# A change to a kernel

A Trainium2 kernel in raw Bass. Each change is traced through the code before it is run; then its result is given, and at the end why.

## The inputs

From the reference program:

~~~python
D_MODEL = 1024
BATCH = 1
SEQ = 256
DEPTH = 2
LRU_WIDTH = D_MODEL // 2
LRU_HEADS = 8
LRU_HEAD_DIM = LRU_WIDTH // LRU_HEADS
CONV_WIDTH = 4
LRU_C = 8.0
RWKV_WIDTH = D_MODEL // 2
RWKV_HEAD_DIM = 64
RWKV_HEADS = RWKV_WIDTH // RWKV_HEAD_DIM
DECAY_LORA = 64
AAA_LORA = 64
GATE_LORA = 128
RWKV_IN = 3 * RWKV_WIDTH + DECAY_LORA + AAA_LORA + GATE_LORA
EVEN_IN = 2 * LRU_WIDTH + RWKV_IN
GN_EPS = 64e-5
DIFF_HEAD_DIM = 64
DIFF_HEADS = D_MODEL // (2 * DIFF_HEAD_DIM)
DIFF_V_DIM = 2 * DIFF_HEAD_DIM
QKV_DIM = 2 * DIFF_HEADS * 2 * DIFF_HEAD_DIM + DIFF_HEADS * DIFF_V_DIM
ROPE_DIM = DIFF_HEAD_DIM // 4
ROPE_THETA = 500000.0
Q_BLOCK = 128
FFN_DIM = 2816
N_EXPERTS = 8
TOP_K = 2
EXPERT_DIM = 3584
RMS_EPS = 1e-6
F32 = jnp.float32
GRID_W = 64
CTX_LEN = 256
QBLK = 128
ROPE_THETA_2 = 10000.0
EPS = 1e-6
POOL_GROUPS = 4
POOL_CH = 64
POOL_DIM = POOL_GROUPS * POOL_CH
POOL_WINDOWS = (2, 4, 8, 16)
HEAD_DIM = 64
GQA_HEADS = 12
GQA_KV_HEADS = 4
MLA_HEADS = 8
MLA_V = 64
def setup_inputs(seed=0):
    out = dict(first_inputs(seed))
    for name, value in second_inputs(seed + 1).items():
        if name != "x":
            out[name + "_2"] = value
    return out
def setup_inputs(seed=0):
    import zlib
    import numpy as np
    out = dict(_drawn_inputs(seed))
    spreads = {}
    factors = {'e_gate_a_b': 8.0,
     'e_gate_x_b': 8.0,
     'e_k_k': 4.963,
     'e_k_a': 2.825,
     'e_gn_w': 3.714,
     'e_gn_b': 3.824,
     'o_k_norm': 3.162,
     'o_lambda_q1': 2.693,
     'o_subln': 3.998,
     'ctx_2': 3.295,
     'l0_ada_b_2': 4.057,
     'l0_norm_mix_2': 5.975,
     'l0_norm_ffn_2': 2.684,
     'l0_pool_scale_2': 5.824,
     'l0_q_gain_2': 8.0,
     'l0_k_gain_2': 8.0,
     'l1_ada_b_2': 4.533,
     'l1_norm_mix_2': 8.0,
     'l1_norm_ffn_2': 2.964,
     'l1_mla_q_a_gain_2': 8.0,
     'l1_mla_kv_a_gain_2': 8.0,
     'l1_mla_w_uq_2': 4.619,
     'l1_mla_q_gain_2': 8.0,
     'l1_mla_k_gain_2': 8.0,
     'l1_na_q_gain_2': 8.0,
     'l1_na_k_gain_2': 8.0,
     'l1_na_rpb_2': 40.765}
    for name, (base, spread) in spreads.items():
        noise = np.random.default_rng([zlib.crc32(name.encode()), seed]).standard_normal(out[name].shape)
        drawn = base * np.exp(spread * noise) if base else spread * noise
        out[name] = jnp.asarray(drawn.astype(out[name].dtype))
    for name, factor in factors.items():
        out[name] = (out[name] * factor).astype(out[name].dtype)
    return out
~~~

## The kernel

This version passes the check below. Parts that the changes do not touch are left out, as marked.

~~~python
import math
import numpy as np
import concourse.bass as bass
from concourse import mybir
from contextlib import ExitStack
P = 128
D = 1024
KD = D // P
T = 256
NT = T // P
F_FFN = 2816
N_EXP = 8
# ... lines 13 to 48 left out
CAP = P
# ... lines 50 to 77 left out
def program(nc, x_in, ctx_in, pos_in, pack_in, const_in, band_in, bias_in, stream_in, out):
# ... lines 79 to 85 left out
    MUL, ADD, SUB, MAX, MIN = ALU.mult, ALU.add, ALU.subtract, ALU.max, ALU.min
    ctx = ExitStack()
    with ctx:
# ... lines 89 to 110 left out
        psum = ctx.enter_context(nc.psum_tensor("psum", [P, 8, 512], f32))
        sems = {}
        def sem(name):
            if name not in sems:
                sems[name] = ctx.enter_context(nc.semaphore(name))
            return sems[name]
# ... lines 117 to 128 left out
        def vec(name, i=0, n=1):
            o = PACK[name][0] + i
            return pack[:, o:o + n]
# ... lines 132 to 145 left out
        O_XN, O_HT, O_W = 0, 2048, 6144
# ... lines 147 to 149 left out
        def step(eng, ins, name):
            ins.then_inc(sem(name), 1)
            counts[name] = counts.get(name, 0) + 1
            eng.wait_ge(sem(name), counts[name])
# ... lines 154 to 179 left out
        def tokens_root_act(act, n):
            act.wait_ge(sem("x_squares"), squares[0])
            act.activation(inv_rms[:, 0:n], ss[:, 0:n], ACT.Sqrt, scale=1.0 / D, bias=eps_col).then_inc(sem("rms_out"), 1)
# ... lines 183 to 191 left out
        def norm_dve(dve, k, src, gain, shift, off, meanwhile=None, summed=False, xn=xn, rstd_ctx=None, bank=0, rooted=False, shared=False):
# ... lines 193 to 198 left out
                step(dve, dve.tensor_copy(rstd_ctx, rstd[:, NT:2 * NT]), "dve_step")
# ... lines 200 to 234 left out
        def first_low_dve(dve, gain, hi, lo):
            for half in range(2):
                dve.wait_ge(sem("x_hi"), half + 1)
                for c in range(4 * half, 4 * half + 4):
                    ins = dve.scalar_tensor_tensor(lo[:, c, :], chunk_ps(c), gain(c), hi[:, c, :].bitcast(f32), MUL, SUB)
                ins.then_inc(sem("x_lo"), 1)
            dve.sem_inc(sem("norm_half"), 1)
            dve.sem_inc(sem("norm_hT"), 1)
# ... lines 243 to 288 left out
        def idle_pe(pe, n, bank=7, cols=512):
            for _ in range(n):
                pe.matmul(psum[:, bank, 0:cols], ident, cst("mask4")[:, 0:cols], start=True, stop=True)
# ... lines 292 to 303 left out
        x_hi, x_lo = [parts(o, 2048, "p (k t) -> p k t", k=KD) for o in (0, 27648)]
# ... lines 305 to 314 left out
        def gate_up_pe(pe, f, at, i, rest=None):
# ... lines 316 to 320 left out
            for part in range(2):
                for k in range(KD):
# ... lines 323 to 325 left out
                    if rest and part == 0 and k == KD // 2:
                        pe.wait_ge(sem("x_lo"), rest)
                    pe.matmul(dst, hi, f["x_hi"][:, k, :], start=(k == 0), stop=False)
                    pe.matmul(dst, hi, f["x_lo"][:, k, :], start=False, stop=False)
                    ins = pe.matmul(dst, lo, f["x_hi"][:, k, :], start=False, stop=(k == KD - 1))
# ... lines 331 to 338 left out
                    dst = psum[:, f["bank"] - 2 * tiles + 2 * j + hf, :]
# ... lines 340 to 347 left out
        def blocks_pe(pe, f, ph, t0, b0, nb, spread, rest=None):
            def gu(i, it=0, rest=None):
                gate_up_pe(pe, f, place(ph, t0, b0, i, it), i, rest)
# ... lines 351 to 353 left out
            gu(0, 0, rest)
# ... lines 355 to 400 left out
        def split_dve(dve, f, at, i, first=0, end=3):
            r, turn, blk = at
            for part in range(first, end):
                o = part * D
                hi, lo = [w[:, (i + turn_by) % 2, o:o + D] if part < 2 else d[:, i % 4, :]
                          for w, d, turn_by in ((w_hi, d_hi, 0), (w_lo, d_lo, f["lo_turn"]))]
                dve.wait_ge(sem(f["name"] + "_w_hi"), blk * 3 + (part + 1))
                ins = dve.tensor_tensor(lo, slot_of[r][:, o:o + D], hi.bitcast(f32), SUB)
                if part == 1:
                    ins.then_inc(sem(f["name"] + "_w_lo"), 1)
                elif part == 2:
                    ins.then_inc(f["used"][r], 1)
        def hidden_dve(dve, f, at, i):
# ... lines 414 to 420 left out
            dve.tensor_tensor(f["h_lo"][:, b, :], f["h"][:, b, :], f["h_hi"][:, b, :].bitcast(f32), SUB)\
               .then_inc(sem(s + "_h"), 1)
        def blocks_dve(dve, f, ph, t0, b0, nb, spread):
            def at(i, it=0):
                return place(ph, t0, b0, i, it)
            def stage(i, it=0):
                hidden_dve(dve, f, at(i, it), i)
                if i + 2 < nb:
                    split_dve(dve, f, at(i + 2, it), i + 2)
# ... lines 430 to 439 left out
        swiglu = blocks("ffn", T, 4, O_W, w_ready, w_used, x_hi, x_lo)
        def ffn_at(name, q, i):
            return place(FIRST[name] % RING, FIRST[name] // RING, q * NB_FFN, i, 0)
        def ffn_pe(pe, q, name, spread=None, f=swiglu, rest=None):
            n0 = FIRST[name]
            pe.wait_ge(sem("x_lo"), q + (2 if q else 1))
            blocks_pe(pe, f, n0 % RING, n0 // RING, q * NB_FFN, NB_FFN, spread, rest)
        def first_ffn_act(act, gain):
            own, nxt = ffn_at("e_ffn", 0, 0), ffn_at("e_ffn", 0, 1)
            act.activation(eps_root, eps_col, ACT.Sqrt)
            for j, cols in ((0, slice(0, 1)), (1, slice(1, 2 * NT))):
# ... lines 451 to 456 left out
                act.activation(inv_rms[:, cols], ss[:, cols], ACT.Sqrt, scale=1.0 / D, bias=eps_col)\
                   .then_inc(sem("rms_out"), 1)
                if j == 0:
                    split_act(act, swiglu, own, 0, 0, 1)
            split_act(act, swiglu, own, 0, 1, 2)
            rows_hi_act(act, 1, gain, x_hi, "x_hi")
# ... lines 463 to 470 stand in the diff
                if ready:
                    act.wait_ge(sem(("norm_half", "norm_hT")[half]), ready)
                act.activation(f["x_hi"][:, ks, :], hT[:, ks, T * cond:T * cond + T], ACT.Copy).then_inc(sem("x_hi"), 1)
        def ffn_x_lo_dve(dve, f, q, cond):
            for half in range(2):
                ks = slice(4 * half, 4 * half + 4)
                dve.wait_ge(sem("x_hi"), 2 * q + half + 1)
                ins = dve.tensor_tensor(f["x_lo"][:, ks, :], hT[:, ks, T * cond:T * cond + T],
                                        f["x_hi"][:, ks, :].bitcast(f32), SUB)
# ... lines 480 to 487 stand in the diff
                meanwhile()
            blocks_dve(dve, f, n0 % RING, n0 // RING, q * NB_FFN, NB_FFN, spread)
# ... lines 490 to 526 left out
        def split_out(name, lhs, hi, lo, xh, xl, piece0):
            whi, wlo = [parts(o, 7 * D, "p (k n) -> p k n", k=7) for o in (hi, lo)]
            x_hi, x_lo = [parts(o, 2048, "p (k t) -> p k t", k=KD) for o in (xh, xl)]
            return {"n0": FIRST[name], "lhs": lhs, "hi": whi, "lo": wlo, "xh": x_hi, "xl": x_lo, "piece0": piece0}
# ... lines 531 to 543 left out
        def out_split_dve(dve, f, meanwhile):
            for i, s in enumerate(OUT_STEPS):
                dve.wait_ge(sem("piece_hi"), f["piece0"] + i + 1)
                if s in X_HALF:
                    ins = dve.tensor_tensor(f["xl"][:, X_HALF[s], :], f["lhs"][:, X_HALF[s], 0:T],
                                            f["xh"][:, X_HALF[s], :].bitcast(f32), SUB)
                else:
                    ins = dve.tensor_tensor(f["lo"][:, s - 1, :], out_weights(f, s), f["hi"][:, s - 1, :].bitcast(f32), SUB)
# ... lines 552 to 554 left out
        def out_split_pe(pe, f, spread=None, between={}):
# ... lines 556 to 577 left out
            for j in range(NT):
                for hf in range(2):
                    for k in range(BY_BANK, KD):
                        if (j, hf, k) in between:
                            between[j, hf, k]()
# ... lines 583 to 600 left out
                step(dve, dve.tensor_tensor(tmp[:, cols], src, scale_row[:, cols], MUL), "dve_step")
# ... lines 602 to 605 left out
                step(dve, dve.tensor_tensor(tmp, src, scale_row, MUL), "dve_step")
                src = tmp
            step(dve, dve.tensor_tensor(dst[:, j, :], dst[:, j, :], src, ADD), "dve_step")
# ... lines 609 to 621 left out
        def ada_act(act):
            act.wait_ge(sem("head_in"), 32)
            act.activation(scT, vec("cond", 0, 16), ACT.Silu).then_inc(sem("small_act"), 1)
# ... lines 625 to 649 left out
        def ada_rows_dve(dve):
            slot_used(dve, ada_slot(0, ADA_SLOTS - 1))
            dve.wait_ge(sem("ada_rows"), 1)
            step(dve, dve.tensor_tensor(ada_rows[0], ada_rows[0], psum[:, 6, 0:COLS], ADD), "ada_rows")
# ... lines 654 to 664 left out
                step(dve, dve.tensor_reduce(dst, parts_ps, AX.X, ADD), "dve_step")
            step(dve, dve.tensor_tensor(mod[l], mod[l], b, ADD), "dve_step")
# ... lines 667 to 671 left out
                    step(dve, dve.scalar_tensor_tensor(geff[:, o:o + 8], sc, 1.0, g, ADD, MUL), "dve_step")
# ... lines 673 to 713 left out
        def e_x_dve(dve):
            for half in range(2):
                ks = slice(4 * half, 4 * half + 4)
# ... lines 717 to 727 left out
        def e_steps_dve(dve, i0, i1):
            for i in range(i0, i1):
                src, hi, lo = e_step(i)
                dve.wait_ge(sem("piece_hi"), 2 + i + 1)
                dve.tensor_tensor(lo, src, hi.bitcast(f32), SUB).then_inc(sem("piece_lo"), 1)
# ... lines 733 to 894 left out
        def lru_gelu_act(act):
            act.wait_ge(sem("pool_out"), 1)
            act.activation(gelu, gelu, ACT.Sigmoid, scale=2.0 * math.sqrt(2.0 / math.pi)).then_inc(sem("lru_act"), 1)
# ... lines 898 to 954 left out
        def rwkv_in_act(act):
# ... lines 956 to 976 left out
            act.activation(t4, t4, ACT.Exp, scale=-1.0).then_inc(sem("rw_act"), 1)
# ... lines 978 to 1313 left out
        def piece_dve(dve, f, i):
            src, hi, lo = piece(f, i)
            dve.wait_ge(sem("piece_hi"), f["piece0"] + i + 1)
            dve.tensor_tensor(lo, src, hi.bitcast(f32), SUB).then_inc(sem("piece_lo"), 1)
# ... lines 1318 to 1364 left out
            step(dve, dve.tensor_tensor(sq, v, v, MUL), "dve_step")
            step(dve, dve.tensor_reduce(ssq, sq, AX.X, ADD), "dve_step")
            rstd = inverse_root_dve(dve, ssq, width)
            step(dve, dve.tensor_tensor(v, v, rstd.unsqueeze(2).to_broadcast([P, groups, width]), MUL), "dve_step")
            if gain is not None:
                step(dve, dve.tensor_tensor(v, v, gain.unsqueeze(1).to_broadcast([P, groups, width]), MUL), "dve_step")
        def rope_dve(dve, x1, x2, cos, sin, tmp, shape):
            a, b = tmp
            step(dve, dve.tensor_tensor(a, x1, sin, MUL), "dve_step")
            step(dve, dve.tensor_tensor(b, x2, sin, MUL), "dve_step")
            step(dve, dve.tensor_tensor(x1, x1, cos, MUL), "dve_step")
            step(dve, dve.tensor_tensor(x2, x2, cos, MUL), "dve_step")
            step(dve, dve.tensor_tensor(x1, x1, b, SUB), "dve_step")
            step(dve, dve.tensor_tensor(x2, x2, a, ADD), "dve_step")
# ... lines 1379 to 1490 left out
        def diff_act(act):
# ... lines 1492 to 1498 left out
            act.activation(dQT, psum[:, 0:4, :].rearrange("p b (c t) -> p (b c) t", c=2), ACT.Copy)\
               .then_inc(sem("q_fm"), 1)
            act.wait_ge(sem("heads_tr"), 2)
            act.activation(dKT[:, 4:8, :], psum[:, 6:8, :].rearrange("p b (c t) -> p (b c) t", c=2), ACT.Copy)\
               .then_inc(sem("q_fm"), 1)
            def exps(n):
# ... lines 1505 to 1508 left out
                for i in range(2):
                    ins = act.activation(dP[:, u, i, 0:w], psum[:, b + i, 0:w], ACT.Exp, bias=d_mx[:, b + i:b + i + 1],
                                         scale=0.125, accum_out=d_rs[:, b + i:b + i + 1])
# ... lines 1512 to 1541 left out
        def diff_pe(pe):
# ... lines 1543 to 1552 left out
            pe.wait_ge(sem("q_fm"), 2)
# ... lines 1554 to 1613 left out
        xe = ar(6144, KD * CAP, "p (k s) -> p k s", k=KD)
# ... lines 1615 to 1622 left out
        before = tables[:, 0:P]
# ... lines 1624 to 1628 left out
        xe_hi, xe_lo = [parts(27648 + D * i, D, "p (k s) -> p k s", k=KD) for i in range(2)]
# ... lines 1630 to 1635 left out
        PAIRS = NB_EXP // 2
# ... lines 1637 to 1661 left out
        def moe_at(v, p):
            return 2 * (p % 2), v * G_EXP + p // 2, v * PAIRS + p
# ... lines 1664 to 1673 left out
        def moe_gather_pe(pe, v):
            pe.wait_ge(sem("moe_pick"), v + 1)
            for half in range(2):
# ... lines 1677 to 1679 left out
                ins.then_inc(sem("moe_gather"), 1)
        def moe_gate_up_pe(pe, at, first=False):
            r, turn, pair = at
            for k in range(KD):
                if first and k % 4 == 0:
                    pe.wait_ge(sem("moe_xe"), k // 4 + 1)
# ... lines 1686 to 1746 left out
        def route_tables_dve(dve):
# ... lines 1748 to 1753 left out
            S(dve.tensor_tensor(router, router, vec("o_ln_ffn", 0, 8).unsqueeze(2).to_broadcast([P, KD, N_EXP]), MUL))
# ... lines 1755 to 1758 left out
        def route_act(act):
# ... lines 1760 to 1764 left out
            act.activation(inv_rms[:, 0:1], ss[:, 0:1], ACT.Sqrt, scale=1.0 / D, bias=eps_col).then_inc(sem("rms_out"), 1)
# ... lines 1766 to 1768 left out
            step(act, act.activation(root_bias, ss[:, 1:2], ACT.Identity, scale=1.0 / D, bias=eps_col), "act_step")
            slot_used(act, FIRST["o_out"] + 2)
            moe_split_act(act, moe_at(0, 0), 0, 0, 1, False)
# ... lines 1772 to 1776 left out
            act.activation(inv_rms[:, 1:2], ss_rest, ACT.Sqrt, scale=1.0 / D, bias=root_bias).then_inc(sem("rms_out"), 1)
# ... lines 1778 to 1798 left out
        def route_dve(dve):
# ... lines 1800 to 1820 left out
            moe_split_lo(dve, moe_at(0, 0), 0, 0, 1)
            route_choice_dve(dve, 1)
            best = top.rearrange("p (j e) -> p e j", j=NT)
            S(dve.tensor_tensor(gts[:, 2:4], best[:, 1, :], best[:, 0, :], SUB))
# ... lines 1825 to 1830 left out
            S(dve.tensor_scalar(over, psum[:, 7, 16:24], float(CAP), None, ALU.is_gt))
# ... lines 1832 to 1840 left out
        def moe_pe(pe):
# ... lines 1842 to 1850 left out
            pe.matmul(psum[:, 7, 8:24].rearrange("p (a e) -> p a e", a=2), cst("ones"),
                      sel[:, :, 0].unsqueeze(1).to_broadcast([P, 2, N_EXP]), start=True, stop=False)
            route_logits_pe(pe, 1)
            first_sum(1, 1)
            idle_pe(pe, 1, 5, 256)
            pe.wait_ge(sem("moe_choice"), 2)
            pe.matmul(psum[:, 7, 8:16], before, sel[:, :, 1], start=False, stop=False)
            pe.matmul(psum[:, 7, 16:24], cst("ones"), sel[:, :, 1], start=False, stop=True).then_inc(sem("moe_routed"), 1)
# ... lines 1859 to 1864 stand in the diff
            moe_gate_up_pe(pe, moe_at(0, 1))
            pe.wait_ge(sem("moe_tables"), 1)
            def visit(v, more):
                for p in range(PAIRS):
                    if p > 0 and (p + 1 < PAIRS or more):
                        if p + 1 == PAIRS:
                            pe.wait_ge(sem("moe_xe"), v + 3)
                        moe_gate_up_pe(pe, moe_at(v, p + 1))
                    moe_down_pe(pe, moe_at(v, p), p)
# ... lines 1874 to 1879 left out
                    if p + 1 < PAIRS:
                        moe_transpose_pe(pe, moe_at(v, p + 1), p + 1, chunks_at(p + 1) if more else (),
                                         () if more else ctx_parts_at(p + 1), more)
                if more:
                    moe_transpose_pe(pe, moe_at(v, PAIRS), 0)
                    moe_gate_up_pe(pe, moe_at(v, PAIRS + 1))
# ... lines 1886 to 1895 left out
                                        stop=not more)
                    if not more:
                        ins.then_inc(sem("moe_sum"), 1)
# ... lines 1899 to 1908 stand in the diff
                src = piece_of(r, q)
                if q == 0:
                    act.wait_ge(e_ready[r], turn * 32 + 32)
                if q == 4:
                    act.wait_ge(e_ready[r + 1], turn * 32 + 32)
                if q < 4:
                    if free:
                        act.wait_ge(sem("moe_gu"), 4 * pair + (q - 3))
                    dst = steps_of(wp_hi[:, 0, :], 2 * q, 2)
                else:
                    act.wait_ge(sem("moe_dn"), 2 * pair + (q - 7 + AHEAD))
                    dst = d_hi[:, 2 * (p % 2) + q - 4, :]
                act.activation(dst, src, ACT.Copy).then_inc(sem("moe_w_hi"), 1)
        def moe_stage_act(act, at, nxt, p, chunks=(), ctx_parts=(), out=None, xe_next=False, between=None):
            if nxt is not None:
                moe_split_act(act, nxt, p + 1, 0, 3)
            act.wait_ge(sem("moe_gu"), 4 * at[2] + 4)
            act.activation(e_silu.rearrange("p (b n) -> p b n", b=2), gate_up[:, :, 0, :], ACT.Silu).then_inc(sem("moe_silu"), 1)
            if xe_next:
                act.activation(xe_hi, xe, ACT.Copy).then_inc(sem("moe_xe_hi"), 1)
            if nxt is not None:
                moe_split_act(act, nxt, p + 1, 3, 5)
            if out is not None:
                moe_out_act(act, out)
            if between:
                between()
            act.wait_ge(sem("moe_tr"), at[2] + 1)
            spare = [psum[:, 7, 2 * P:3 * P], psum[:, 7, 3 * P:4 * P]]
            for src, k in zip(spare, chunks):
                act.activation(xe[:, k, :], src, ACT.Copy, scale=vec("o_ln_ffn", k))
            for src, (c, j) in zip(spare, ctx_parts):
                act.activation(hT[:, c, T + j * P:T + j * P + P], src, ACT.Identity,
                               bias=mod[0][:, c, 1:2], scale=ge(0, 0, 1, c))
            act.activation(eh_hi, psum[:, 7, 0:2 * P].rearrange("p (b t) -> p b t", b=2), ACT.Copy)\
               .then_inc(sem("moe_h_hi"), 1)
            if nxt is not None:
                moe_split_act(act, nxt, p + 1, 5, 6)
        def moe_out_act(act, v):
            act.wait_ge(sem("moe_dn"), v * NB_EXP + (NB_EXP + AHEAD))
            for hf in range(2):
                act.activation(oute_hi[:, hf, :], psum[:, 4 + hf, :], ACT.Copy, scale=gate_s)\
                   .then_inc(sem("moe_out_act"), 1)
        def moe_act(act):
            route_act(act)
            moe_split_act(act, moe_at(0, 0), 0, 1, 3, False)
            act.wait_ge(sem("moe_choice"), 3)
            act.activation(gates[:, 0:2], gts[:, 2:4], ACT.Sigmoid, scale=-1.0)
            act.activation(gates[:, 2:4], gts[:, 2:4], ACT.Sigmoid).then_inc(sem("small_act"), 1)
            act.activation(junk[:, 0:2], cst("freq")[:, 0:2], ACT.Silu)
            n_more = moe_more(act)
# ... lines 1959 to 1965 stand in the diff
                    moe_stage_act(act, moe_at(v, p), moe_at(v, p + 1) if more or p + 1 < PAIRS else None, p,
                                  chunks_at(p) if more else (), () if more else ctx_parts_at(p),
                                  xe_next=more and p + 1 == PAIRS,
                                  between=(lambda: l0_piece_act(act, 0)) if not more and p + 1 == PAIRS else None)
                    if not more and p == CTX_AT + KD:
                        act.activation(l0_x[1][0], hT[:, :, T:2 * T], ACT.Copy).then_inc(sem("l0_x_hi"), 1)
                if more:
                    moe_stage_act(act, moe_at(v, PAIRS), moe_at(v, PAIRS + 1), 0, out=v)
# ... lines 1974 to 1978 left out
            visit(n_more, False)
        def moe_pool(pool):
# ... lines 1981 to 1986 stand in the diff
            n_more = moe_more(pool)
            pool.wait_ge(sem("moe_rows_in"), 16)
# ... lines 1989 to 2000 left out
        def moe_pick_dve(dve, v, j):
            at = visit_col(v, j)
# ... lines 2003 to 2018 stand in the diff
                src = piece_of(r, q)
                hi, lo = [steps_of(w[:, 0, :], 2 * q, 2) if q < 4 else d[:, 2 * (p % 2) + q - 4, :]
                          for w, d in ((wp_hi, d_hi), (wp_lo, d_lo))]
                eng.wait_ge(sem("moe_w_hi"), 6 * pair + (q + 1))
                ins = eng.tensor_tensor(lo, src, hi.bitcast(f32), SUB)
# ... lines 2024 to 2027 left out
        def moe_stage_dve(dve, at, nxt, p, out=None, xe_next=None, index=False):
            if nxt is not None:
                moe_split_lo(dve, nxt, p + 1, 0, 3)
            moe_hidden_dve(dve, at)
            if xe_next is not None:
                dve.wait_ge(sem("moe_xe_hi"), xe_next + 3)
                dve.tensor_tensor(xe_lo, xe, xe_hi.bitcast(f32), SUB).then_inc(sem("moe_xe"), 1)
            if nxt is not None:
                moe_split_lo(dve, nxt, p + 1, 3, 5)
            if out is not None:
                moe_out_dve(dve, out)
# ... lines 2039 to 2049 left out
        def moe_out_dve(dve, v):
            for hf in range(2):
                dve.wait_ge(sem("moe_out_act"), 2 * v + (hf + 1))
                ins = dve.scalar_tensor_tensor(oute_lo[hf], psum[:, 4 + hf, :].rearrange("p (k t) -> p k t", k=2), gate_s,
                                               oute_hi[:, hf, :].bitcast(f32).rearrange("p (k t) -> p k t", k=2), MUL, SUB)
            ins.then_inc(sem("moe_out_dve"), 1)
        def moe_weights_pool(pool):
# ... lines 2057 to 2060 left out
            S(pool.tensor_tensor(gap, first, second, SUB))
# ... lines 2062 to 2067 left out
        def moe_more_visits_pool(pool):
# ... lines 2069 to 2073 left out
            S(pool.tensor_tensor(rank, rank, over, SUB))
# ... lines 2075 to 2084 left out
        def moe_more_values_pool(pool):
# ... lines 2086 to 2088 left out
            for dst, src in ((vsel, sel), (vpos, pos), (vwgt, wgt)):
                for n in range(extra):
                    own = which_tmp[:, 0:NT, :]
                    S(pool.tensor_tensor(own, which[:, n, :].unsqueeze(1).to_broadcast([P, NT, N_EXP]),
# ... lines 2093 to 2095 left out
                    S(pool.tensor_tensor(dst[:, 2 * (N_EXP + n):2 * (N_EXP + n) + NT], own[:, :, 0], own[:, :, 1], ADD))
            step(pool, pool.tensor_scalar(vpos[:, 2 * N_EXP:2 * MAX_VISITS], vpos[:, 2 * N_EXP:2 * MAX_VISITS], -float(CAP),
                                          None, ADD), "pool_out")
# ... lines 2099 to 2106 stand in the diff
            moe_split_lo(dve, nxt, 1, 0, 2)
            moe_hidden_dve(dve, own)
            moe_split_lo(dve, nxt, 1, 2, 4)
# ... lines 2110 to 2116 left out
        def moe_hidden_lo_dve(dve):
            dve.tensor_tensor(eh_lo, psum[:, 7, 0:2 * P].rearrange("p (b t) -> p b t", b=2), eh_hi.bitcast(f32), SUB)\
               .then_inc(sem("moe_h"), 1)
        def moe_dve(dve):
            route_dve(dve)
            moe_first_dve(dve)
            def visit(v, more, first=False):
                for p in range(1, PAIRS):
                    if not more and p + 1 == PAIRS:
                        l0_lo_dve(dve, 1, slice(0, KD), 1)
                    moe_stage_dve(dve, moe_at(v, p), moe_at(v, p + 1) if more or p + 1 < PAIRS else None, p,
                                  xe_next=v if more and p + 1 == PAIRS else None, index=more)
# ... lines 2129 to 2138 left out
                if more:
                    moe_stage_dve(dve, moe_at(v, PAIRS), moe_at(v, PAIRS + 1), 0, out=v)
# ... lines 2141 to 2159 left out
        def spread_out_dve(dve, q, dst, bank=6):
            dve.wait_ge(sem("spread_ps"), q + 1)
            step(dve, dve.tensor_copy(dst, psum[:, bank:bank + 2, :].rearrange("p b n -> p (b n)")), "spread_ev")
        def spread_dve(dve, q, layer, idx, cond, dst, diag, bank=6):
            spread_diag_dve(dve, layer, idx, cond, diag)
            spread_out_dve(dve, q, dst, bank)
        def spread_pe(pe, q, diag, bank=6):
# ... lines 2167 to 2169 left out
            ins.then_inc(sem("spread_ps"), 1)
        at_mx, at_rs, at_rc = sm("at_mx", 4), sm("at_rs", 4), sm("at_rc", 4)
# ... lines 2172 to 2178 stand in the diff
                un, b = units[n], 2 * (n % 2)
                if n >= 2:
                    pe.wait_ge(sem("at_exp"), u0 + n - 1)
                for i in range(2):
                    ins = pe.matmul(psum[:, b + i, 0:un["keys"]], un["q"][i], un["k"][i], start=True, stop=True)
                ins.then_inc(sem("at_s"), 1)
            def turn(n):
                b = n % 2
                if u0 + n >= 2:
                    pe.wait_ge(sem("at_o"), u0 + n - 1)
                for i in range(2):
                    pe.wait_ge(sem("at_norm"), 2 * (u0 + n) + i + 1)
                    for c in range(units[n]["keys"] // P):
                        ins = pe.transpose(psum[:, 4 + 2 * b + i, c * P:(c + 1) * P], probs[:, b, i, c * P:(c + 1) * P],
                                           ident)
                ins.then_inc(sem("at_t"), 1)
            def values(n):
                un, b = units[n], n % 2
                nb = un["keys"] // P
                pe.wait_ge(sem("at_tev"), u0 + n + 1)
                for c in range(nb):
                    for i in range(2):
                        rows = un["rows"][i]
                        ins = pe.matmul(psum[rows:rows + 64, 4 + 2 * b, 0:P], un["v"][i][c], pT[:, b, i, c, :],
                                        start=(c == 0), stop=(c == nb - 1))
                ins.then_inc(sem("at_pv"), 1)
            for s in attn_slots(len(units)):
                if s < len(units):
# ... lines 2207 to 2212 stand in the diff
                    values(s - 3)
        def attn_act(act, units, probs, pT, scale, between={}):
            u0 = at_n["act"]
            at_n["act"] += len(units)
            def exps(n):
                b, keys = n % 2, units[n]["keys"]
# ... lines 2219 to 2221 left out
                for i in range(2):
                    ins = act.activation(probs[:, b, i, 0:keys], psum[:, 2 * b + i, 0:keys], ACT.Exp,
                                         bias=at_mx[:, 2 * b + i:2 * b + i + 1], scale=scale,
                                         accum_out=at_rs[:, 2 * b + i:2 * b + i + 1])
                ins.then_inc(sem("at_exp"), 1)
            def turned(n):
                b, keys = n % 2, units[n]["keys"]
# ... lines 2229 to 2231 left out
                act.activation(pT[:, b, :, 0:keys // P, :],
                               psum[:, 4 + 2 * b:6 + 2 * b, 0:keys].rearrange("p i (c q) -> p i c q", q=P),
                               ACT.Copy).then_inc(sem("at_tev"), 1)
            def out(n):
                act.wait_ge(sem("at_pv"), u0 + n + 1)
                for rows, dst in units[n]["o"]:
                    ins = act.activation(dst, psum[rows, 4 + 2 * (n % 2), 0:P], ACT.Copy)
                ins.then_inc(sem("at_o"), 1)
            for s in attn_slots(len(units)):
                if s < len(units):
                    exps(s)
                if s in between:
                    between[s]()
                if 0 <= s - 1 < len(units):
                    turned(s - 1)
                if 0 <= s - 2 < len(units):
                    out(s - 2)
        def attn_dve(dve, units, probs, scale, ready=None, between={}):
            u0 = at_n["dve"]
            at_n["dve"] += len(units)
            def S(ins, name="dve_step"):
                step(dve, ins, name)
            def maxima(n):
# ... lines 2255 to 2258 left out
                if units[n]["bias"] is not None:
                    S(dve.tensor_tensor(psum[:, b:b + 2, 0:T], psum[:, b:b + 2, 0:T], units[n]["bias"], ADD))
                S(dve.tensor_reduce(at_mx[:, b:b + 2], psum[:, b:b + 2, 0:units[n]["keys"]], AX.X, MAX))
                S(dve.tensor_scalar(at_mx[:, b:b + 2], at_mx[:, b:b + 2], -scale, None, MUL), "at_max")
            def normalise(n):
# ... lines 2264 to 2266 left out
                for i in range(2):
                    w = probs[:, b, i, 0:units[n]["keys"]]
                    dve.tensor_scalar(w, w, at_rc[:, 2 * b + i:2 * b + i + 1], None, MUL).then_inc(sem("at_norm"), 1)
            for s in range(len(units) + 1):
                if s < len(units):
# ... lines 2272 to 2274 left out
                if s in between:
                    between[s]()
# ... lines 2277 to 2280 left out
        g_probs = ar(20480, 2048, "p (u i k) -> p u i k", u=2, i=2)
        g_pT = ar(22528, 2048, "p (u i b q) -> p u i b q", u=2, i=2, b=4)
# ... lines 2283 to 2311 left out
        def l0_piece_dve(dve, i):
            src, hi, lo = l0_piece(i)
            dve.wait_ge(sem("piece_hi"), L0_PIECE0 + i + 1)
            dve.tensor_tensor(lo, src, hi.bitcast(f32), SUB).then_inc(sem("piece_lo"), 1)
        def l0_lo_dve(dve, cond, ks, turn):
            dve.wait_ge(sem("l0_x_hi"), turn)
            hi, lo = l0_x[cond]
            dve.tensor_tensor(lo[:, ks, :], hT[:, ks, T * cond:T * cond + T], hi[:, ks, :].bitcast(f32), SUB)\
# ... lines 2320 to 2322 left out
        def l0_units():
            out = []
            for j in range(4):
                keys = 4 * P if j < 2 else 2 * P
                k0 = 4 * P - keys
                for p in (1, 2, 3, 4, 5, 0):
                    hs = HEADS0[2 * p:2 * p + 2]
                    kv = [h // 3 for h in hs]
                    rows = [64 * (h % 2) for h in hs]
                    out.append({"keys": keys, "bias": None,
                                "q": [gQT[64 * i:64 * i + 64, p, j * P:(j + 1) * P] for i in range(2)],
                                "k": [gKT[64 * i:64 * i + 64, kv[i] // 2, k0:4 * P] for i in range(2)],
                                "v": [[g_in[:, b, 1280 + 64 * kv[i]:1344 + 64 * kv[i]] for b in range(k0 // P, 4)]
                                      for i in range(2)],
                                "rows": rows,
                                "o": [(slice(r, r + 64), mixT[2 + h // 2][r:r + 64, j * P:(j + 1) * P])
                                      for r, h in zip(rows, hs)]})
            return out
# ... lines 2341 to 2393 left out
        def l0_pe(pe):
# ... lines 2395 to 2405 left out
            pe.wait_ge(sem("q_fm"), 3)
# ... lines 2407 to 2413 left out
            def pooled():
                for m in range(2):
                    for c in range(2):
                        ins = pe.matmul(psum[:, 6 + m, c * T:c * T + T], mat("pool_w")[:, c * P:(c + 1) * P],
                                        dT[:, m, c, :], start=True, stop=True)
                ins.then_inc(sem("pool_y"), 1)
# ... lines 2420 to 2426 stand in the diff
                if k < G_PLAIN:
                    return pe.matmul(dst, mixT[k][:, j * P:(j + 1) * P], g_weights(slot_of, k)[:, cols],
# ... lines 2429 to 2434 left out
            def rows(ks, j, hf):
                for k in ks:
# ... lines 2437 to 2460 left out
            for n, ks in enumerate((range(0, 3), range(3, 6), range(6, 8))):
                rows(ks, 1, 1).then_inc(w_used[(n_out + n) % RING], 1)
# ... lines 2463 to 2484 left out
        def g_split_dve(dve, k0, k1):
            for k in range(k0, k1):
                dve.wait_ge(sem("piece_hi"), G_PIECE0 + k - G_PLAIN + 1)
                dve.tensor_tensor(g_weights(r_slot, k), g_weights(slot_of, k), g_hi(k).bitcast(f32), SUB)
                dve.tensor_tensor(g_mix(k).rearrange("p (m n) -> p m n", m=2), mixT[k].rearrange("p (m n) -> p m n", m=2),
                                  g_xh(k).bitcast(f32), SUB).then_inc(sem("piece_lo"), 1)
        def l0_act(act):
# ... lines 2492 to 2521 left out
            act.activation(gQT[:, 1:6, :], psum[:, 1:6, :], ACT.Copy).then_inc(sem("q_fm"), 1)
# ... lines 2523 to 2525 left out
            act.activation(gQT[:, 0, :], psum[:, 5, :], ACT.Copy).then_inc(sem("q_fm"), 1)
            def pooled_out():
                act.wait_ge(sem("pool_y"), 1)
                for c in range(2):
                    ins = act.activation(mixT[c][:, 0:T], psum[:, 6, c * T:c * T + T], ACT.Copy,
                                         scale=vec("l0_pool_scale_2", c))
                ins.then_inc(sem("q_fm"), 1)
            attn_act(act, l0_units(), g_probs, g_pT, 0.125, {1: pooled_out})
            g_split_act(act)
        def l0_heads_dve(dve, q):
# ... lines 2536 to 2544 left out
            S(dve.tensor_tensor(v, v, rstd.unsqueeze(3).to_broadcast([P, 4, n, 64]), MUL))
            a = 0
            for name, g in gains:
                S(dve.tensor_tensor(v[:, :, a:a + g, :], v[:, :, a:a + g, :],
                                    mat(name).unsqueeze(1).unsqueeze(1).to_broadcast([P, 4, g, 64]), MUL))
# ... lines 2550 to 2553 left out
        def l0_dve(dve):
# ... lines 2555 to 2572 left out
            def pooled_out():
# ... lines 2574 to 2634 left out
        def last_ffn_act(act):
# ... lines 2636 to 2640 left out
            def values(j, cs):
                for c in cs:
                    ins = act.activation(last_hv[:, c, TOKENS[j]], last_ps(j, c), ACT.Identity, bias=last_shift(c),
                                         scale=last_gain(c))
                step(act, ins, "act_step")
            def high(j, ks):
                act.activation(x_hi[:, ks, TOKENS[j]], last_hv[:, ks, TOKENS[j]], ACT.Copy).then_inc(sem("x_hi"), 1)
# ... lines 2648 to 2651 left out
            act.activation(inv_rms[:, 0:1], ss[:, 0:1], ACT.Sqrt, scale=1.0 / D, bias=eps_col).then_inc(sem("rms_out"), 1)
# ... lines 2653 to 2661 left out
            act.activation(inv_rms[:, 1:2], ss_rest, ACT.Sqrt, scale=1.0 / D, bias=root_bias).then_inc(sem("rms_out"), 1)
# ... lines 2663 to 2677 left out
        def last_ffn_dve(dve, scale_row, tmp):
# ... lines 2679 to 2687 left out
            def low(j, ks, n):
                dve.wait_ge(sem("x_hi"), n)
# ... lines 2690 to 2709 left out
            low(1, slice(2, 4), 10).then_inc(sem("x_lo"), 1)
# ... lines 2711 to 2713 left out
            low(1, slice(4, 8), 11).then_inc(sem("x_lo"), 1)
# ... lines 2715 to 2737 left out
        def pair_pe(pe):
            pe.wait_ge(sem("x_lo"), 3)
            for i in range(N_PAIR):
                half = i // NB_FFN
                if i == NB_FFN:
                    pe.wait_ge(sem("x_lo"), 4)
# ... lines 2744 to 2763 left out
        def pair_act(act):
# ... lines 2765 to 2771 left out
            for i in range(N_PAIR):
# ... lines 2773 to 2778 left out
                if turn:
                    n, c = turn
                    act.wait_ge(sem("pair_tr"), KD * n + c + 1)
                    dst, gain, shift = ((ctx_fm[:, c, :], ge(1, 0, 1, c), mod[1][:, c, 1:2]) if n else
# ... lines 2783 to 2788 left out
                if i == CTX_TURN + KD:
                    act.wait_ge(sem("pair_ev"), 2 * KD)
                    act.activation(x_hi, ctx_fm, ACT.Copy).then_inc(sem("px_hi"), 1)
# ... lines 2792 to 2805 left out
        def pair_dve(dve):
            for i in range(N_PAIR):
# ... lines 2808 to 2823 left out
                if i == CTX_TURN + KD:
                    dve.wait_ge(sem("px_hi"), 5)
                    dve.tensor_tensor(x_lo, ctx_fm, x_hi.bitcast(f32), SUB).then_inc(sem("px_lo"), 1)
# ... lines 2827 to 2888 left out
        def l1_piece_dve(dve, i):
            src, hi, lo = l1_piece(i)
            dve.wait_ge(sem("piece_hi"), L1_PIECE0 + i + 1)
            dve.tensor_tensor(lo, src, hi.bitcast(f32), SUB).then_inc(sem("piece_lo"), 1)
# ... lines 2893 to 2981 left out
        def l1_pe(pe):
# ... lines 2983 to 3059 left out
            attn_pe(pe, l1_units(), m_probs, m_pT, between={0: na_keys, 1: lambda: pe.wait_ge(sem("l1_act"), L1_FM + 4)})
            pe.wait_ge(sem("at_o"), at_n["pe"])
            out_split_pe(pe, l1_split, lambda: spread_pe(pe, 4, l1_diag))
        def l1_act(act):
# ... lines 3064 to 3113 left out
            act.activation(mqT[0:96], psum[0:96, 0:4, :].rearrange("p b (h t) -> p (b h) t", h=2), ACT.Copy,
                           scale=96.0 ** -0.5).then_inc(sem("l1_act"), 1)
# ... lines 3116 to 3134 left out
        def l1_dve(dve):
# ... lines 3136 to 3144 left out
            def key_rows(j0):
                v = mk[:, j0:j0 + NT, :].rearrange("p j (g d) -> p j g d", g=8)
                for j in range(j0, j0 + NT):
                    S(dve.tensor_copy(mk[:, j, :].rearrange("p (g d) -> p g d", g=8)[:, :, 64:96],
                                      m_in[:, j, C_KR:C_KR + 32].unsqueeze(1).to_broadcast([P, 8, 32])))
# ... lines 3150 to 3158 left out
            for half in range(2):
                ks = slice(4 * half, 4 * half + 4)
                dve.wait_ge(sem("px_hi"), half + 6)
                dve.tensor_tensor(l1_x[0][1][:, ks, :], hT[:, ks, 0:T], l1_x[0][0][:, ks, :].bitcast(f32), SUB)\
# ... lines 3163 to 3171 left out
            for c in range(2):
                S(dve.tensor_scalar(ckvT[:, c, :], psum[:, 2 + c, :], vec("l1_mla_kv_a_gain_2", c), None, MUL),
# ... lines 3174 to 3183 left out
            for c in range(3):
                S(dve.tensor_scalar(cqT[:, c, :], psum[:, 2 + c // 2, (c % 2) * T:(c % 2) * T + T],
                                    vec("l1_mla_q_a_gain_2", c), None, MUL), "l1_dve" if c == 2 else "dve_step")
# ... lines 3187 to 3269 left out
                sp.dma_start(out[:, 512 * b:512 * b + 512], x[:, 512 * b:512 * b + 512]).then_inc(sem("stored"), 16)
            sp.wait_ge(sem("stored"), 16 * 2 * NT)
# ... lines 3272 to 3278 stand in the diff
        def _(pe):
            pe.wait_ge(sem("head_in"), 32)
# ... lines 3281 to 3293 left out
            idle_pe(pe, 2)
            ffn_pe(pe, 0, "e_ffn", rest=2)
            raw_turn_pe(pe)
            idle_pe(pe, 2, 2)
# ... lines 3298 to 3304 left out
        def _(act):
# ... lines 3306 to 3310 left out
            act.activation(lexp, lz, ACT.Exp, scale=-1.0).then_inc(sem("lru_act"), 1)
# ... lines 3312 to 3338 left out
            first_ffn_act(act, lambda c: vec("e_ln_ffn", c))
# ... lines 3340 to 3346 left out
        def _(dve):
            dve.wait_ge(sem("x_in"), 16)
            norm_dve(dve, 0, x_tm, lambda c: vec("e_ln_mix", c), None, 0, lambda: dve.wait_ge(sem("head_in"), 32))
# ... lines 3350 to 3357 left out
            lru_dve(dve)
            rwkv_keys_dve(dve)
            rwkv_in_dve(dve)
# ... lines 3361 to 3371 stand in the diff
                add_tile_tokens_dve(dve, 0, x_tm, j)
                dve.sem_inc(sem("route_x"), 1)
            raw_lo_dve(dve, lambda c: vec("o_ln_mix", c), x_hi, x_lo)
# ... lines 3375 to 3437 left out
def stream(i):
# ... lines 3439 to 3466 left out
    ffn(FIRST["e_ffn"], i["e_ffn_gate"][0], i["e_ffn_up"][0], i["e_ffn_down"][0])
# ... lines 3468 to 3514 left out
~~~

## The check

Each version is built for the chip and then run in the instruction-level simulator with its race detector on. The run must end, and the outputs must be finite and agree with the reference within bounds. A version can fail by a data race, a semaphore race, a deadlock, NaN or inf, wrong values, a read of memory that it has not written, or a refusal by the build. The simulator fills memory that was never written with NaN and refuses most reads of bytes that still belong to an earlier tile.

## Change 1, to the kernel above

~~~diff
--- before.py
+++ after.py
@@ -463,8 +463,6 @@
             split_act(act, swiglu, own, 0, 2, 3)
             split_act(act, swiglu, nxt, 1)
             blocks_act(act, swiglu, FIRST["e_ffn"] % RING, FIRST["e_ffn"] // RING, 0, NB_FFN)
-        def first_weights_pool(pool):
-            split_dve(pool, swiglu, ffn_at("e_ffn", 0, 0), 0, 1, 2)
         def ffn_x_hi_act(act, f, cond, ready=None):
             for half in range(2):
                 ks = slice(4 * half, 4 * half + 4)
@@ -480,8 +478,6 @@
             ins.then_inc(sem("x_lo"), 1)
         def ffn_dve(dve, q, name, spread=None, meanwhile=None, f=swiglu):
             n0 = FIRST[name]
-            if q == 0:
-                dve.wait_ge(sem("ffn_w_lo"), 1)
             split_dve(dve, f, ffn_at(name, q, 0), 0, 2, 3)
             split_dve(dve, f, ffn_at(name, q, 1), 1)
             if meanwhile:
@@ -1859,6 +1855,7 @@
             idle_pe(pe, 1, 6)
             pe.wait_ge(sem("norm_xn"), 5)
             moe_gather_pe(pe, 0)
+            idle_pe(pe, 1, 6)
             n_more = moe_more(pe)
             moe_gate_up_pe(pe, moe_at(0, 0), True)
             moe_transpose_pe(pe, moe_at(0, 0), 0)
@@ -1899,10 +1896,14 @@
             with pe.Fori(0, n_more) as v:
                 visit(v, True)
             visit(n_more, False)
+        def picked(k):
+            return psum[:, 4 + k // 4, (k % 4) * CAP:(k % 4) * CAP + CAP]
         def moe_xe_act(act, half):
-            ks = slice(4 * half, 4 * half + 4)
-            act.wait_ge(sem("moe_xe_own"), half + 1)
-            act.activation(xe_hi[:, ks, :], xe[:, ks, :], ACT.Copy).then_inc(sem("moe_xe_hi"), 1)
+            act.wait_ge(sem("moe_gather"), half + 1)
+            for c in range(4):
+                k = 4 * half + c
+                ins = act.activation(xe_hi[:, k, :], picked(k), ACT.Copy, scale=vec("o_ln_ffn", k))
+            ins.then_inc(sem("moe_xe_hi"), 1)
         def moe_split_act(act, at, p, first=0, end=6, free=True):
             r, turn, pair = at
             for q in range(first, end):
@@ -1959,7 +1960,7 @@
             moe_split_act(act, moe_at(0, 0), 0, 3, 4, False)
             for half in range(2):
                 moe_xe_act(act, half)
-                moe_split_act(act, moe_at(0, 0), 0, 4 + half, 5 + half, False)
+            moe_split_act(act, moe_at(0, 0), 0, 4, 6, False)
             moe_stage_act(act, moe_at(0, 0), moe_at(0, 1), 0)
             def visit(v, more):
                 for p in range(1, PAIRS):
@@ -1981,6 +1982,7 @@
             pool.wait_ge(sem("norm_xn"), 5)
             pool.dma_start(x_rows.rearrange("(j p) d -> p j d", p=P), x_tm).then_inc(sem("moe_rows_in"), 16)
             moe_weights_pool(pool)
+            pool.wait_ge(sem("moe_xe"), 2)
             moe_split_lo(pool, moe_at(0, 0), 0, 4, 6)
             moe_more_visits_pool(pool)
             moe_more_values_pool(pool)
@@ -2003,16 +2005,12 @@
             ins = dve.tensor_scalar(pick[:, j, :], cst("iota"), vpos[:, at], vsel[:, at], ALU.is_equal, MUL)
             if j + 1 == NT:
                 ins.then_inc(sem("moe_pick"), 1)
-        def moe_xe_rows_dve(dve, half):
-            ks = slice(4 * half, 4 * half + 4)
-            dve.wait_ge(sem("moe_gather"), half + 1)
-            gain = vec("o_ln_ffn", 4 * half, 4).unsqueeze(2).to_broadcast([P, 4, CAP])
-            step(dve, dve.tensor_tensor(xe[:, ks, :], psum[:, 4 + half, :].rearrange("p (c s) -> p c s", c=4), gain, MUL),
-                 "moe_xe_own")
         def moe_xe_lo_dve(dve, half):
-            ks = slice(4 * half, 4 * half + 4)
             dve.wait_ge(sem("moe_xe_hi"), half + 1)
-            dve.tensor_tensor(xe_lo[:, ks, :], xe[:, ks, :], xe_hi[:, ks, :].bitcast(f32), SUB).then_inc(sem("moe_xe"), 1)
+            for c in range(4):
+                k = 4 * half + c
+                ins = dve.scalar_tensor_tensor(xe_lo[:, k, :], picked(k), vec("o_ln_ffn", k), xe_hi[:, k, :].bitcast(f32), MUL, SUB)
+            ins.then_inc(sem("moe_xe"), 1)
         def moe_split_lo(eng, at, p, first=0, end=6):
             r, turn, pair = at
             for q in range(first, end):
@@ -2099,8 +2097,6 @@
         def moe_first_dve(dve):
             own, nxt = moe_at(0, 0), moe_at(0, 1)
             moe_split_lo(dve, own, 0, 1, 3)
-            moe_xe_rows_dve(dve, 0)
-            moe_xe_rows_dve(dve, 1)
             moe_xe_lo_dve(dve, 0)
             moe_split_lo(dve, own, 0, 3, 4)
             moe_xe_lo_dve(dve, 1)
@@ -2172,7 +2168,7 @@
         at_n = {"pe": 0, "act": 0, "dve": 0}
         def attn_slots(n):
             return range(n + 3)
-        def attn_pe(pe, units, probs, pT, between={}):
+        def attn_pe(pe, units, probs, pT, between={}, rest=0):
             u0 = at_n["pe"]
             at_n["pe"] += len(units)
             def scores(n):
@@ -2207,6 +2203,8 @@
                     scores(s)
                 if s in between:
                     between[s]()
+                if rest and s - 1 == len(units):
+                    idle_pe(pe, rest, 2 * ((len(units) - 2) % 2))
                 if 0 <= s - 2 < len(units):
                     turn(s - 2)
                 if 0 <= s - 3 < len(units):
@@ -2420,7 +2418,7 @@
             def pooled_out():
                 pe.wait_ge(sem("q_fm"), 5)
                 pe.wait_ge(sem("pool_yev"), 1)
-            attn_pe(pe, l0_units(), g_probs, g_pT, between={1: pooled, 2: lambda: pe.wait_ge(sem("q_fm"), 4), 3: pooled_out})
+            attn_pe(pe, l0_units(), g_probs, g_pT, between={1: pooled, 2: lambda: pe.wait_ge(sem("q_fm"), 4), 3: pooled_out}, rest=1)
             pe.wait_ge(sem("at_o"), at_n["pe"])
             def part(k, j, hf):
                 dst, cols = psum[:, 2 * j + hf, :], slice(hf * 512, hf * 512 + 512)
@@ -3272,7 +3270,6 @@
         @block.gpsimd
         def _(pool):
             lru_gelu_pool(pool)
-            first_weights_pool(pool)
             moe_pool(pool)
             l1_keys_pool(pool)
         @block.tensor
@@ -3361,11 +3358,11 @@
             rwkv_dve(dve)
             rwkv_out_dve(dve)
             first_row_dve(dve, 0, slice(0, 1))
+            ada_rows_dve(dve)
             first_row_dve(dve, 1, slice(1, 2 * NT))
+            split_dve(dve, swiglu, ffn_at("e_ffn", 0, 0), 0, 0, 2)
+            first_low_dve(dve, lambda c: vec("e_ln_ffn", c), x_hi, x_lo)
             step(dve, dve.tensor_copy(ctx_rstd, inv_rms[:, NT:2 * NT]), "dve_step")
-            ada_rows_dve(dve)
-            split_dve(dve, swiglu, ffn_at("e_ffn", 0, 0), 0, 0, 1)
-            first_low_dve(dve, lambda c: vec("e_ln_ffn", c), x_hi, x_lo)
             ffn_dve(dve, 0, "e_ffn", None, lambda: ada_mods_dve(dve, 0))
             first_pieces_dve(dve, qkv_split, 0, 1)
             for j in range(NT):
~~~

### Trace

1. Hunks in order.
 - `first_weights_pool` is deleted: GpSimd's split of part 1 of the first FFN block (w_hi, w_lo, `ffn_w_lo`).
 - `ffn_dve` loses `dve.wait_ge(sem("ffn_w_lo"), 1)` for q = 0.
 - `moe_pe` gains `idle_pe(pe, 1, 6)` after the gather: PSUM bank 6, 512 columns.
 - `picked(k)` is new, and `moe_xe_act` reads PSUM banks 4 and 5, waits `moe_gather`, and writes `xe_hi`.
 - ACT does both `xe` halves and then split pieces 4 and 5 together.
 - `moe_pool` gains a wait for `moe_xe` at 2.
 - `moe_xe_rows_dve` goes, with `moe_xe_own` and the first write of `xe`; `moe_xe_lo_dve` reads PSUM; two calls go.
 - `attn_pe` gains `rest`, an idle matmul into a score bank; `l0_pe` passes `rest=1`.
 - The GpSimd block drops its call.
 - The DVE block moves `ada_rows_dve`, the two-part split, and the `ctx_rstd` copy.

2. Part 1 of the split. Does `ffn_w_lo` still reach 1, once? `split_dve(dve, swiglu, ffn_at("e_ffn", 0, 0), 0, 0, 2)` runs part 0 (waits `ffn_w_hi` 1) and part 1 (waits 2). Only part 1 does `ins.then_inc(sem(f["name"] + "_w_lo"), 1)`. The total stays 1, as when GpSimd ran part 1 alone. The old DVE wait protected part 2's `f["used"][r]`, which frees a slot that GpSimd might still be reading. Parts 0, 1 and 2 are now all DVE instructions on one queue, which the Trainium skill (PSUM page) calls strict FIFO for VectorE. The `used` increment sits on the last read of the slot, so removing the wait exposes nothing.

3. Can DVE hang at that split, now before `first_low_dve`? ACT's order is j = 0 root, `split_act(..., 0, 1)`, j = 1 root, `split_act(act, swiglu, own, 0, 1, 2)`, then `rows_hi_act`. The printed route to `ffn_w_hi` 2 therefore precedes `x_hi`. DVE needs `ffn_w_hi` 1 and 2, then `x_hi` 1 and 2, in the same order. No cycle is visible. PE's first FFN wait is on `x_lo` 1 and later 2, both from `first_low_dve`, which does not wait on PE's gate matmuls.

4. `ada_rows_dve` moved ahead of `first_row_dve(1)`. It waits for the last ada slot and for `ada_rows` 1, then reads bank 6. Could PE produce the ada rows only after work that needs `first_row_dve(1)`? That would be a cycle. The PE block's lines between `head_in` and `idle_pe(pe, 2)` are left out, as is the body of `first_row_dve`. The printed lines show no such dependence. As to data, bank 6 is read under the same two waits, only earlier relative to DVE work, so a later rewrite of bank 6 is no closer.

5. The `ctx_rstd` copy reads `inv_rms[:, NT:2 * NT]`, columns 2 and 3, now after `first_low_dve`. Is anything overwriting them meanwhile? The printed ACT writes after j = 1 are splits and `rows_hi_act`. Later printed writes to `inv_rms` belong to later norms or routing, such as `inv_rms[:, 0:1]`. The copy is a `step`, completed before `ffn_dve`, and the printed interval has no reader of `ctx_rstd`.

6. MoE rows. k = 0: `psum[:, 4, 0:128]`; k = 3: `[4, 384:512]`; k = 4: `[5, 0:128]`; k = 7: `[5, 384:512]`. The old read was `psum[:, 4 + half, :]` with c, s, the same mapping, and gain column k equals `4 * half + c`. ACT Copy with an AP scale on PSUM has the form that `moe_stage_act` uses. DVE's `scalar_tensor_tensor` has one PSUM tensor and one SBUF tensor, within the PSUM page's limit of one PSUM tensor input. The result is gain·x − hi, the wanted low part.

7. Bank collisions. ACT reads bank 4 after `moe_gather` 1, while PE fills bank 5. DVE reads bank 4 only after `moe_xe_hi` 1, which ACT's fourth instruction of the half posts, while ACT reads bank 5. DVE reads bank 5 after 2. ACT next goes to pieces 4 and 5, which are SBUF only. When can PE reuse banks 4 and 5? `moe_gate_up_pe(..., True)` waits `moe_xe` 1 at k = 0 and 2 at k = 4, and `moe_xe` 2 is posted on DVE's last bank 5 read. Downs follow on the same queue. Ordered.

8. `xe` is no longer written for visit 0. Who reads it? The printed readers are `act.activation(xe_hi, xe, ACT.Copy)` and the matching DVE subtract, both under `xe_next`, true only for `more` at p + 1 = PAIRS. Before that, `xe[:, k, :]` is written from `spare` by the `chunks`. `chunks_at` is left out, but a chunk not refilled would already have held visit 0's tokens in the passing code. As for `xe_hi`, offset 27648 was `x_lo`; `moe_gather` follows PE's earlier reads in PE order and DVE's earlier work through `moe_pick`. No `moe_xe_own` waiter remains among printed lines.

9. The GpSimd wait. `moe_xe` 2 needs ACT's `moe_xe_hi` 2. ACT calls `moe_more(act)` before that. Does `moe_more` wait for `moe_more_visits_pool`, now behind the new wait? In the old code GpSimd's `moe_split_lo(..., 4, 6)` already stood ahead of that function and waited `moe_w_hi` 6, which ACT posts only after `moe_more(act)`. Such a dependence would already have been a cycle, so the passing version excludes it. `moe_weights_pool` remains ahead of the new wait. DVE's way to `moe_xe` 2 needs `moe_w_hi` 2, 3 and 4, all posted by ACT before `moe_xe_act`. `moe_xe` is incremented by DVE alone, and later counts only rise (`v + 3`).

10. ACT's reorder: `moe_w_hi` 5 and 6 now follow `xe_hi` 2. Their consumers are GpSimd's split, which waits `moe_xe` 2 anyway, and later work. The `moe_dn` thresholds for pair 0 are unchanged, and q = 5 already stood after both halves.

11. Added `idle_pe(pe, 1, 6)`: same bank and width as the idle a few lines earlier. Between them come a wait and the gather into 4 and 5. Apart from `gate_up`, whose definition is left out, the MoE lines printed read 4, 5 and 7. No bank 6 user is seen in the interval.

12. `rest=1` in l0. `l0_units` gives 4 × 6 = 24 units, and slots run 0 to 26. The idle falls at s = 25, into bank 2·(22 % 2) = 0, the first score bank of unit 22. `scores(23)` only waited `at_exp` u0 + 22, covering units 0 to 21, so is `exps(22)` still reading bank 0? At s = 24 PE ran `turn(22)`, which waited `at_norm` up to 2·(u0 + 22) + 2. `normalise(22)` works on the probabilities that the exps of unit 22 wrote, so it comes after them; its opening wait is left out, but PE's transpose depends on that same order. Unit 23 uses banks 2 and 3. The output projection's bank 0 matmuls come later on PE, after `at_o`, so the idle junk does not enter an open sum. `ident` serves the attention transposes; whether `mask4` still stands then is not printed.

13. Weighing: the data and semaphore paths close. The riskiest new access is the direct sharing of banks 4 and 5 by ACT and DVE, closed by `dve.wait_ge(sem("moe_xe_hi"), half + 1)` and PE's `moe_xe` wait. The remaining doubt is a hang from the earlier `ada_rows_dve`, where PE's order is not shown. The forecast is a pass.

Verdict before the run: it passes the check (chance of passing: 83 in 100).

### Result

The version passed the check.

## Why change 1 passed

A near version failed with a data race:

~~~text
PsumBankConflict: PSUM bank conflict (core 0): PE WRITE(psum) and the earlier DVE READ(psum) both use PSUM bank 7, partitions 0-31, and nothing orders them: the earlier instruction is DVE instruction #715 and engine PE is only synchronized with DVE instructions through #714.
Prior Instruction I-15837 : DVE TensorScalarPtr out=[dt.float32@small_set+531:[[768, 128], [1, 8]]] in=[dt.float32@psum_set+3600:[[4096, 128], [1, 8]], 128] op0=AluOpType.is_gt reverse0=False op1=AluOpType.bypass reverse1=False apply_transpose=False is_tensor_scalar_addr=False is_scalar_tensor_tensor=False is_tensor_tensor_scan=False negate_second_output=False  update:S[dve_step]++1
[cut]
~~~

From that version to this one:

~~~diff
--- before.py
+++ after.py
@@ -1856,5 +1856,5 @@
             pe.wait_ge(sem("norm_xn"), 5)
             moe_gather_pe(pe, 0)
-            idle_pe(pe, 1)
+            idle_pe(pe, 1, 6)
             n_more = moe_more(pe)
             moe_gate_up_pe(pe, moe_at(0, 0), True)
@@ -1904,6 +1904,5 @@
                 k = 4 * half + c
                 ins = act.activation(xe_hi[:, k, :], picked(k), ACT.Copy, scale=vec("o_ln_ffn", k))
-                if c % 2:
-                    ins.then_inc(sem("moe_xe_hi"), 1)
+            ins.then_inc(sem("moe_xe_hi"), 1)
         def moe_split_act(act, at, p, first=0, end=6, free=True):
             r, turn, pair = at
@@ -2008,8 +2007,7 @@
                 ins.then_inc(sem("moe_pick"), 1)
         def moe_xe_lo_dve(dve, half):
+            dve.wait_ge(sem("moe_xe_hi"), half + 1)
             for c in range(4):
                 k = 4 * half + c
-                if c % 2 == 0:
-                    dve.wait_ge(sem("moe_xe_hi"), k // 2 + 1)
                 ins = dve.scalar_tensor_tensor(xe_lo[:, k, :], picked(k), vec("o_ln_ffn", k), xe_hi[:, k, :].bitcast(f32), MUL, SUB)
             ins.then_inc(sem("moe_xe"), 1)
@@ -2031,5 +2029,5 @@
             moe_hidden_dve(dve, at)
             if xe_next is not None:
-                dve.wait_ge(sem("moe_xe_hi"), xe_next + 5)
+                dve.wait_ge(sem("moe_xe_hi"), xe_next + 3)
                 dve.tensor_tensor(xe_lo, xe, xe_hi.bitcast(f32), SUB).then_inc(sem("moe_xe"), 1)
             if nxt is not None:
~~~

The place most easily broken is the new idle matmul after `moe_gather_pe(pe, 0)`: a filler write that must find a PSUM bank no other engine is using. The passing line is `idle_pe(pe, 1, 6)`. The near version had `idle_pe(pe, 1)`, whose default is `bank=7`.

The message names a PE write and a DVE read in bank 7. The PE instruction is cut from it; of the lines that differ, only the idle matmul writes that bank. The DVE instruction reads 8 columns at element 3600 with `is_gt`. Since 7 × 512 + 16 = 3600, this is `S(dve.tensor_scalar(over, psum[:, 7, 16:24], float(CAP), None, ALU.is_gt))`. PE was synchronized only through DVE #714, and the read is #715, so the waits PE had made did not cover it.

Bank 6 avoids that read. The later transpose into bank 7 stands behind the gate matmuls, which wait on `moe_xe`. DVE posts that in `moe_first_dve`, after `route_dve`.

The rule is in the message and in the Trainium skill's PSUM page: two engines must not use one bank and quadrant unordered, whatever the columns. The finer `moe_xe_hi` counts also differ, but the message does not concern them; no run of them with bank 6 is shown.

On a chip. No chip run of this version is shown, and a pass in the simulator leaves that open.

The trace in hindsight. The forecast was right. Step 11 decided it: the added idle has the "same bank and width as the idle a few lines earlier", and bank 7 is among the banks in use. It did not name the `is_gt` read that makes the choice of bank matter, and step 13 called banks 4 and 5 the riskiest instead. Steps 3, 4, 8, 9, 11 and 12 rested partly on left-out lines: the early PE block and `first_row_dve`, `chunks_at`, `moe_more`, the definition of `gate_up`, and the start of `normalise`. The pass settles, for the simulator, the doubt in step 13 about a hang from the earlier `ada_rows_dve`, and the open points in steps 8 and 12.

To carry over. When a filler matmul is added, take its bank, the default included, and look for any other engine's access to that bank that PE's earlier waits do not cover, even at other columns.
